# A change to a kernel

A Trainium2 kernel in raw Bass. Each change is traced through the code before it is run; then its result is given, and at the end why.

## The inputs

From the reference program:

~~~python
D_MODEL = 1024
BATCH = 1
SEQ = 2048
DEPTH = 2
DEC_BATCH = 1
DEC_SEQ = 64
PAST_LEN = 1024
CHUNK = 64
Q_BLOCK = 128
EPS = 1e-6
ROPE_BASE = 10000.0
MLA_HEADS = 8
QK_NOPE = 64
QK_ROPE = 32
V_HEAD = 64
Q_LORA = 384
KV_LORA = 256
M_HEADS = 4
M_DK = 64
M_DV = 128
G_HEADS = 8
G_DK = 128
G_DV = 128
CONV_W = 4
MIX_A = MLA_HEADS * V_HEAD + M_HEADS * M_DV
MIX_C = G_HEADS * G_DV
G_CONV_CH = 2 * G_HEADS * G_DK + G_HEADS * G_DV
IN_A_SIZES = (Q_LORA, KV_LORA, QK_ROPE, M_HEADS * M_DK, M_HEADS * M_DK, M_HEADS * M_DV,
              M_HEADS, M_HEADS, M_HEADS * M_DV, MIX_A)
IN_C_SIZES = (G_CONV_CH, G_HEADS, G_HEADS, MIX_C)
IN_A_DIM = sum(IN_A_SIZES)
IN_C_DIM = sum(IN_C_SIZES)
kernel_name = 'hybrid_mla_mlstm_gdn_stream_step'
~~~

The reference program's inputs, by name, type and shape:

~~~text
x_prompt: float32 [1, 2048, 1024]
x_sample: float32 [1, 64, 1024]
c_prompt: float32 [1, 1024]
c_sample: float32 [1, 1024]
cache_kv_latent: float32 [1, 1024, 256]
cache_k_rope: float32 [1, 1024, 32]
state_mlstm_C: float32 [1, 4, 64, 128]
state_mlstm_n: float32 [1, 4, 64]
state_mlstm_m: float32 [1, 4]
state_gdn_S: float32 [1, 8, 128, 128]
state_gdn_conv: float32 [1, 3, 3072]
a_w_ada: float32 [1024, 3072]
a_b_ada: float32 [3072]
a_g_norm: float32 [1024]
a_w_in: float32 [1024, 3240]
a_g_q_a: float32 [384]
a_w_q_b: float32 [384, 8, 96]
a_g_kv_a: float32 [256]
a_w_kv_b: float32 [256, 8, 128]
a_b_i: float32 [4]
a_b_f: float32 [4]
a_g_out: float32 [4, 128]
a_w_out: float32 [1024, 1024]
c_w_ada: float32 [1024, 3072]
c_b_ada: float32 [3072]
c_g_norm: float32 [1024]
c_w_in: float32 [1024, 4112]
c_w_conv: float32 [4, 3072]
c_a_log: float32 [8]
c_dt_bias: float32 [8]
c_g_out: float32 [128]
c_w_out: float32 [1024, 1024]
g_final: float32 [1024]
~~~

## The kernel

This version passes the check below. Parts that the changes do not touch are left out, as marked.

~~~python
from contextlib import ExitStack
import concourse.bass as bass
from concourse import mybir
F32 = mybir.dt.float32
ALU = mybir.AluOpType
ACT = mybir.ActivationFunctionType
AXX = mybir.AxisListType.X
P = 128
D = 1024
SEQ = 2048
DEC = 64
PAST = 1024
KD = D // P
# ... lines 14 to 18 left out
DQ = DN + DR
# ... lines 20 to 23 left out
C_Q, C_KV, C_MQ, C_MV, C_G, C_MO, C_Z, W_A = 0, 384, 672, 1184, 1696, 1704, 2216, 3240
W_C = GC + 2 * GH + GH * GD
# ... lines 26 to 31 left out
class Chain:
    def __init__(self, eng, sem, per_round=0):
        self.eng, self.sem, self.n, self.base, self.k = eng, sem, per_round, 0, 0
    def round(self, t):
        assert self.k in (0, self.n), (self.k, self.n)
        self.base, self.k = t * self.n, 0
    def link(self, ins):
        self.k += 1
        ins.then_inc(self.sem, 1)
        self.eng.wait_ge(self.sem, self.base + self.k)
def later(count):
    return not isinstance(count, int) or count > 0
def tile_rounds(eng, body):
    for t in range(2):
        body(t, t, 0, t + 1)
    with eng.Fori(1, NT // 2 - 1) as i:
        for u in range(2):
            body(i * 2 + u, u, i, i * 2 + u + 1)
# ... lines 50 to 108 stand in the diff
        def sb(name, shape):
            return ctx.enter_context(nc.sbuf_tensor(name, shape, F32))
# ... lines 111 to 117 stand in the diff
            ("consts_in", "vec_in", "bcast_in", "cols_done", "cols_out", "silu_t", "silu_done", "own", "zeroed"))
        block = ctx.enter_context(nc.Block())
        @block.sync
        def _(sp):
            sp.dma_start(K["cs"][:, :, :], io["cos_sin"].rearrange("p (t c) -> p t c", c=DR)).then_inc(consts_in, 16)
            sp.dma_start(K["consts"][:, :, :], io["consts"].rearrange("p (c n) -> p c n", n=P)).then_inc(consts_in, 16)
            at = 0
            for name, n in (("c_prompt", 8), ("c_sample", 8), ("a_b_ada", 24), ("a_g_norm", 8), ("a_g_q_a", 3),
                            ("c_b_ada", 24), ("c_g_norm", 8)):
                src = io[name]
                src = src.rearrange("a (r p) -> (a r) p", p=P) if len(src.shape) == 2 else \
                    src.rearrange("(r p) -> r p", p=P)
# ... lines 130 to 136 stand in the diff
                              ("g_gout", "c_g_out"), ("a_log", "c_a_log"),
                              ("dt_b", "c_dt_bias")):
                src = io[name]
                if len(src.shape) == 2:
                    src = src.rearrange("a b -> (a b)")
                act.dma_start(K[dst], src.partition_broadcast(P)).then_inc(bcast_in, 16)
            act.wait_ge(cols_out, 1)
            nc.scalar.activation(tc[:, :], K["cols"][:, 0:16], ACT.Tanh, scale=0.5).then_inc(silu_t, 1)
            act.wait_ge(bcast_in, 16 * 7)
            mod.store(act, sc["gate"])
        @block.tensor
        def _(pe):
            ident = K["consts"][:, 0, :]
            pe.wait_ge(consts_in, 32)
            pe.wait_ge(vec_in, 16 * 8)
# ... lines 152 to 158 stand in the diff
            dve.wait_ge(cols_done, 2)
            nc.vector.tensor_copy(K["cols"][:, :], ps_vec[:, 0:83]).then_inc(cols_out, 1)
            ch.link(nc.vector.tensor_copy(K["wconv"][:, :], ps_vec[:, 128:224]))
# ... lines 162 to 168 stand in the diff
            nc.gpsimd.memset(K["abb"][:, :, :], 0.0).then_inc(zeroed, 1)
            nc.gpsimd.memset(K["expo"][:, :], -0.5).then_inc(zeroed, 1)
            pool.wait_ge(zeroed, 3)
def load_wkv(sp, io, wk, wv, loaded):
    w = io["a_w_kv_b"]
    for k in range(2):
        for dst, c0 in ((wk, 0), (wv, DN)):
            sp.dma_start(dst[:, k, :].rearrange("p (h d) -> p h d", d=DN),
                         w[k * P:(k + 1) * P, :, c0:c0 + DN]).then_inc(loaded, 16)
def project_a(nc, io, sc, K):
    with ExitStack() as ctx:
        def sb(name, shape):
            return ctx.enter_context(nc.sbuf_tensor("a_" + name, shape, F32))
        def sem(name):
            return nc.alloc_semaphore("a_" + name)
        w_in = sb("w_in", [P, KD, W_A])
# ... lines 185 to 187 left out
        x = [sb(f"x{u}", [P, D]) for u in range(2)]
        xn = sb("xn", [P, D])
        hT = [sb(f"hT{u}", [P, KD, P]) for u in range(2)]
        junk = sb("junk", [P, D])
# ... lines 192 to 205 left out
        pst = [ctx.enter_context(nc.psum_tensor(f"a_pst{i}", [P, 4, P], F32)) for i in range(2)]
        psp = [ctx.enter_context(nc.psum_tensor(f"a_psp{i}", [P, 512], F32)) for i in range(2)]
        bank = [ctx.enter_context(nc.psum_tensor(f"a_bank{i}", [P, 512], F32)) for i in range(4)]
# ... lines 209 to 227 left out
        block = ctx.enter_context(nc.Block())
        @block.sync
        def _(sp):
            names = list(PARTS)
            for name, (c0, c1) in PARTS.items():
# ... lines 233 to 237 left out
                sp.dma_start(w_in[:, :, c0:c1], io["a_w_in"][:, c0:c1].rearrange("(k p) n -> p k n", p=P)).then_inc(part_in[name], 16)
            def store(t, u, i, nxt):
                n = rows(t)
                sp.wait_ge(lat_scaled, t + 1)
                out = io["p_kv"][bass.ds(t * P, P), :] if n == P else io["s_kv"]
                sp.dma_start(out, ckr[:n, 0:KVL]).then_inc(st_c, 16)
                b, c = slot("mv", t)
                sp.wait_ge(freed[b], c)
                sp.dma_start(sc["ym"][bass.ds(t * P, n), 0:S_G], ym[:n, :]).then_inc(st_y, 16)
                b, c = slot("v", t)
                sp.wait_ge(freed[b], c)
                sp.wait_ge(roped, t + 1)
                out = io["p_kr"][bass.ds(t * P, P), :] if n == P else io["s_kr"]
                sp.dma_start(out, qf[:n, H, DN:]).then_inc(st_r, 16)
                sp.dma_start(sc["v"][bass.ds(t * P, n), :], v[:n, :]).then_inc(st_v, 16)
                sp.wait_ge(gates_out, t + 1)
                sp.dma_start(sc["ym"][bass.ds(t * P, n), S_G:S_W], gt[:n, :]).then_inc(st_g, 16)
            tile_rounds(sp, store)
# ... lines 256 to 279 left out
        def _(pe):
            def turn_x(t):
                n = rows(t)
                pe.wait_ge(x_scaled, t + 1)
                for k in range(KD):
# ... lines 285 to 292 left out
            def proj(t, u, name, c0, w):
                n = rows(t)
                o, done = claim(name, t)
                for k in range(KD):
                    mm = nc.tensor.matmul(o[:n, 0:w], hT[u][:, k, :n], w_in[:, k, c0:c0 + w],
                                          start=(k == 0), stop=(k == KD - 1))
# ... lines 299 to 357 left out
        def _(act):
            ch = Chain(act, act_own, 1)
            def square_x(t, u, i):
                n = rows(t)
                act.wait_ge(x_in[u], 16 * (i + 1))
                nc.scalar.activation(junk[:n, :], x[u][:n, :], ACT.Square, scale=float(D) ** -0.5,
                                     accum_out=xs[:n, 0:1]).then_inc(x_squared, 1)
                act.wait_ge(x_squared, t + 1)
            def turned_x(t, u):
                n = rows(t)
                s = PROMPT if n == P else SAMPLE
                for k in range(KD):
                    if k % 4 == 0:
                        act.wait_ge(xT_done, 2 * t + 1 + k // 4)
                    ins = nc.scalar.activation(hT[u][:, k, :n], pst[k // 4][:, k % 4, :n], ACT.Identity,
                                               bias=K["shift"][:, 0, k, s:s + 1], scale=K["scale"][:, 0, k, s:s + 1])
# ... lines 374 to 381 left out
            def body(t, u, i, nxt):
                n = rows(t)
                ch.round(t)
                if nxt is not None:
                    square_x(nxt, 1 - u, i + u)
                for name, src, width, col in (("qa", qa, QL, 0), ("ckr", ckr, KVL, 1)):
                    b, c = slot(name, t)
                    act.wait_ge(freed[b], c)
                    ins = nc.scalar.activation(junk[:n, 0:width], src[:n, 0:width], ACT.Square,
                                               scale=float(width) ** -0.5, accum_out=ls[:n, col:col + 1])
# ... lines 392 to 406 left out
                nc.scalar.activation(tz[:n, 0, :], o[:n, :], ACT.Tanh, scale=0.5).then_inc(free, 1)
                o, free = take("z0", t)
                nc.scalar.activation(tz[:n, 1, :], o[:n, :], ACT.Tanh, scale=0.5).then_inc(z_tanh, 1)
                for half in range(2):
                    o, free = take(f"q{half}", t)
                    nc.scalar.activation(qf[:n, half * 4:half * 4 + 4, :],
                                         o[:n, 0:384].rearrange("p (h d) -> p h d", d=DQ), ACT.Copy,
                                         scale=float(DQ) ** -0.5).then_inc(free, 1)
# ... lines 415 to 419 left out
                nc.scalar.activation(tz[:n, 2, :], o[:n, :], ACT.Tanh, scale=0.5).then_inc(z_tanh, 1)
# ... lines 421 to 434 left out
        def _(dve):
            ch = Chain(dve, dve_own, 14)
            def scale_x(t, u):
                n = rows(t)
                dve.wait_ge(x_squared, t + 1)
                nc.vector.tensor_scalar(xs[:n, 1:2], xs[:n, 0:1], EPS, None, ALU.add).then_inc(x_mean, 1)
# ... lines 441 to 449 left out
            def body(t, u, i, nxt):
                n = rows(t)
                ch.round(t)
# ... lines 453 to 461 left out
                nc.vector.tensor_scalar(ls[:n, 2:4], ls[:n, 0:2], EPS, None, ALU.add).then_inc(lat_mean, 1)
# ... lines 463 to 467 left out
                nc.vector.tensor_tensor(K["mif"][:n, bass.ds(t, 1), :].rearrange("p a g -> p (a g)"),
                                        o[:n, 0:8], K["b_if"][:n, :], ALU.add).then_inc(free, 1)
# ... lines 470 to 480 left out
                ch.link(nc.vector.tensor_scalar(tz[:n, 0:2, :], tz[:n, 0:2, :], 1.0, 0.5, ALU.add, ALU.mult))
# ... lines 482 to 500 left out
                nc.vector.tensor_tensor(x2, rt[:n, 2], rt[:n, 3], ALU.add).then_inc(roped, 1)
# ... lines 502 to 508 left out
                ch.link(nc.vector.tensor_scalar(tz[:n, 2, :], tz[:n, 2, :], 1.0, 0.5, ALU.add, ALU.mult))
# ... lines 510 to 518 left out
def project_past(nc, io, sc, K):
    with ExitStack() as ctx:
        def sb(name, shape):
            return ctx.enter_context(nc.sbuf_tensor("b_" + name, shape, F32))
        def sem(name):
            return nc.alloc_semaphore("b_" + name)
        wk = sb("wk", [P, 2, H * DN])
        wv = sb("wv", [P, 2, H * DV])
        c = sb("c", [P, NP, KVL])
        kr = sb("kr", [P, NP, DR])
# ... lines 529 to 535 stand in the diff
                             "st_v", "st_k", "own"))
        ident = K["consts"][:, 0, :]
        block = ctx.enter_context(nc.Block())
        @block.sync
        def _(sp):
            load_wkv(sp, io, wk, wv, w_in)
            sp.dma_start(c[:, :, :], io["cache_kv_latent"].rearrange("(t p) c -> p t c", p=P)).then_inc(c_in, 16)
            sp.dma_start(kr[:, :, :], io["cache_k_rope"].rearrange("(t p) c -> p t c", p=P)).then_inc(c_in, 16)
# ... lines 544 to 551 left out
        def _(pe):
            pe.wait_ge(w_in, 64)
            pe.wait_ge(c_in, 32)
            for t in range(NP):
# ... lines 556 to 561 left out
                nc.tensor.transpose(psr[:DR, 0:P], kr[:, t, :], ident).then_inc(turned, 1)
                pe.wait_ge(turned_out, t + 1)
                for k in range(2):
                    mm = nc.tensor.matmul(psv[:, :], cT[:, k, :], wv[:, k, :], start=(k == 0), stop=(k == 1))
                mm.then_inc(v_done, 1)
                for hp in range(4):
                    for k in range(2):
# ... lines 569 to 584 stand in the diff
            for t in range(NP):
                ch.round(t)
                dve.wait_ge(turned, t + 1)
                nc.vector.tensor_copy(cT[:, :, :], pst[:, 0:256].rearrange("p (k n) -> p k n", n=P)).then_inc(turned_out, 1)
                cols = slice(t * P, (t + 1) * P)
                ch.link(nc.vector.tensor_copy(kT[DN:DQ, :, cols], psr[:DR, 0:P].unsqueeze(1).broadcast_to([DR, H, P])))
                dve.wait_ge(k_done, t + 1)
# ... lines 592 to 598 stand in the diff
            return ctx.enter_context(nc.sbuf_tensor("c_" + name, shape, F32))
        def sem(name):
            return nc.alloc_semaphore("c_" + name)
        HALF = 8
        kT = sb("kT", [DQ, H, SEQ + DEC])
        v = sb("v", [P, NT + 1, H * DV])
        q = [sb(f"q{u}", [DQ, H, P]) for u in range(2)]
# ... lines 606 to 614 left out
        ps = ctx.enter_context(nc.psum_tensor("c_ps", [P, SEQ], F32))
        pst = [ctx.enter_context(nc.psum_tensor(f"c_pst{i}", [P, 4, P], F32)) for i in range(2)]
        pso = [ctx.enter_context(nc.psum_tensor(f"c_pso{i}", [P, 4, P], F32)) for i in range(2)]
# ... lines 618 to 625 left out
        turned = sem("turned")
# ... lines 627 to 666 left out
        block = ctx.enter_context(nc.Block())
# ... lines 668 to 716 left out
        def _(pe):
            def scores(s):
# ... lines 719 to 726 left out
                for i in range(pieces[t]):
# ... lines 728 to 730 left out
                    for a in range(c0, c1, 512):
                        b = min(a + 512, c1)
                        o = place[s, i] * HALF * P + a - c0
                        mm = nc.tensor.matmul(ps[:n, o:o + b - a], q[k % 2][:, h, :n],
                                              kT[:, h, col0[t] + a:col0[t] + b], start=True, stop=True)
                    mm.then_inc(scored, 1)
            def turn(s, g):
# ... lines 738 to 746 left out
                mm.then_inc(turned, 1)
# ... lines 748 to 795 left out
        def copy_turned(eng, copy, s, g):
# ... lines 797 to 799 left out
            eng.wait_ge(turned, c)
# ... lines 801 to 806 left out
        def _(act):
            def copy(out, src):
                return nc.scalar.activation(out, src, ACT.Copy)
            for s in STEPS:
                mine = copies(s - 1, 1) if 1 <= s <= N else []
                for i in range(2):
                    if i < len(mine):
                        copy_turned(act, copy, s - 1, mine[i])
                    if s < N and i < pieces[head(s)[0]]:
                        t, h = head(s)
                        n = rows(t)
                        if i == 0:
                            act.wait_ge(row_max, s + 1)
                            if s >= 2:
                                act.wait_ge(turned, last_group(s - 2))
                        c0, c1 = i * HALF * P, min((i + 1) * HALF * P, keys[t])
                        o = place[s, i] * HALF * P
                        nc.scalar.activation(prob[s % 2][:n, c0:c1], ps[:n, o:o + c1 - c0], ACT.Exp,
# ... lines 825 to 834 left out
        def _(dve):
            ch = Chain(dve, den_own)
            for s in STEPS:
                if s < N:
                    t, h = head(s)
                    n = rows(t)
                    for i in range(pieces[t]):
# ... lines 842 to 844 left out
                        if t != TS and i == pieces[t] - 1:
                            d = o + c1 - c0 - P
                            nc.vector.tensor_tensor(ps[:, d:d + P], ps[:, d:d + P], diag, ALU.add).then_inc(masked, 1)
                            dve.wait_ge(masked, mask_no[s])
                        if pieces[t] == 1:
                            nc.vector.tensor_reduce(negmax[:n, s % 2:s % 2 + 1], ps[:n, o:o + c1 - c0], AXX, ALU.max,
                                                    negate=True).then_inc(row_max, 1)
                        else:
                            nc.vector.tensor_reduce(part[:n, s % 2, i:i + 1], ps[:n, o:o + c1 - c0], AXX,
# ... lines 854 to 862 left out
                if s >= 12 and s == H * k + 12:
                    t, u = order[k], k % 2
                    n = rows(t)
                    if pieces[t] == 2:
                        ch.link(nc.vector.tensor_tensor(sums[u][:n, :, 0], sums[u][:n, :, 0], sums[u][:n, :, 1],
                                                        ALU.add))
# ... lines 869 to 877 left out
def mlstm(nc, io, sc, K):
    with ExitStack() as ctx:
        def sb(name, shape):
            return ctx.enter_context(nc.sbuf_tensor("m_" + name, shape, F32))
        def sem(name):
            return nc.alloc_semaphore("m_" + name)
        w_out = sb("w_out", [P, KD, D])
        gate = sb("gate", [P, 2, D])
# ... lines 886 to 888 left out
        mix = [sb(f"mix{u}", [P, D]) for u in range(2)]
        x = [sb(f"x{u}", [P, D]) for u in range(2)]
        xo = sb("xo", [P, D])
# ... lines 892 to 914 left out
        mixT = sb("mixT", [P, KD, P])
        bank = [ctx.enter_context(nc.psum_tensor(f"m_bank{i}", [P, 512], F32)) for i in range(8)]
        filled = [sem(f"filled{b}") for b in range(8)]
        freed = [sem(f"freed{b}") for b in range(8)]
        w_in, init_in, init_set, init_own, g_cut, m_ready, e_ready, qw_ready, kw_ready = (
            sem(n) for n in ("w_in", "init_in", "init_set", "init_own", "g_cut", "m_ready", "e_ready", "qw_ready",
# ... lines 921 to 926 left out
        ident, upto, after, negm, ones = (K["consts"][:, j, :] for j in (0, 1, 2, 4, 6))
        eye4 = K["consts"][0:MH, 0, 0:MH]
        def at(name, t):
            last = isinstance(t, int) and t == TS
            first = isinstance(t, int) and t == 0
            return {"qk": (0, 2 * t + 1), "numA": (0, 2 * t + 2), "numB": (1, 2 * t + 1), "mixT0": (1, 2 * t + 2),
                    "CA": (2, t + 1), "CB": (3, t + 1),
                    "gT": (4, 1 if first else 3 * t), "D": (4, 2 if first else 3 * t + 1),
# ... lines 935 to 943 left out
        def take(eng, name, t):
            b, c = at(name, t)
            eng.wait_ge(filled[b], c)
            return bank[b], freed[b]
        def used(eng, name, t):
            b, c = at(name, t)
            eng.wait_ge(freed[b], c)
        def by_head(ap, n, width=P):
            return ap.rearrange("p (h n) -> p h n", n=width)[:, :, :n]
        block = ctx.enter_context(nc.Block())
        @block.sync
        def _(sp):
            sp.dma_start(w_out[:, :, :], io["a_w_out"].rearrange("(k p) n -> p k n", p=P)).then_inc(w_in, 16)
            for s in range(2):
                sp.dma_start(gate[:, s, :], sc["gate"][s, 0, :].partition_broadcast(P)).then_inc(w_in, 16)
# ... lines 959 to 991 left out
            with nc.allow_non_contiguous_dma(reason="normalisers and maxima, 512 values"):
                for s, pre in enumerate("ps"):
                    sp.dma_start(io[pre + "_C"].rearrange("h k v -> k h v"), C[s][:, :, 0:MV]).then_inc(out_stored, 16)
                    sp.dma_start(io[pre + "_n"].rearrange("h k -> k h").unsqueeze(2), C[s][:, :, MV:]).then_inc(out_stored, 16)
                    last = mrow[1][:, P - 1:P] if s == PROMPT else mrow[0][:, DEC - 1:DEC]
                    sp.dma_start(io[pre + "_m"].rearrange("a h -> h a"), last).then_inc(out_stored, 16)
# ... lines 998 to 1019 left out
        def _(pe):
# ... lines 1021 to 1045 left out
            def project(t, half):
# ... lines 1047 to 1050 left out
                for k in range(KD):
                    mm = nc.tensor.matmul(o[:n, :], mixT[:, k, :n], w_out[:, k, half * 512:(half + 1) * 512],
                                          start=(k == 0), stop=(k == KD - 1))
# ... lines 1054 to 1057 left out
            def body(t, u, i, nxt):
# ... lines 1059 to 1061 left out
                o, done = claim(pe, "D", t)
# ... lines 1063 to 1082 left out
                if isinstance(t, int) and t == 1:
                    pe.wait_ge(w_in, 48)
# ... lines 1085 to 1128 left out
        def _(act):
            act.wait_ge(lf_e, 1)
            nc.scalar.activation(lt[:, :, :], lt[:, :, :], ACT.Exp, scale=-1.0).then_inc(lf_l, 1)
            act.wait_ge(lf_l, 1)
            nc.scalar.activation(lt[:, :, :], lt[:, :, :], ACT.Ln, bias=1.0).then_inc(lf_l, 1)
            def split_heads(dst, o, n, free, scale=1.0):
                nc.scalar.activation(dst[:, 0:MH:2, :n], by_head(o[0:MK, 0:2 * P], n), ACT.Copy, scale=scale)
                nc.scalar.activation(dst[:, 1:MH:2, :n], by_head(o[MK:P, 0:2 * P], n), ACT.Copy,
                                     scale=scale).then_inc(free, 1)
            def copies(t, u):
                n = rows(t)
                for name, dst, scale in (("qT", qT, 1.0), ("kT", kT, MK ** -0.5)):
                    o, free = take(act, name, t)
                    split_heads(dst, o, n, free, scale)
# ... lines 1143 to 1148 left out
            def body(t, u, i, nxt):
# ... lines 1150 to 1154 left out
                used(act, "D", t)
# ... lines 1156 to 1165 left out
        def _(dve):
            ch = Chain(dve, init_own)
# ... lines 1168 to 1175 left out
            prep = Chain(dve, lf_ready, 4)
            own = Chain(dve, dve_own, 10)
# ... lines 1178 to 1181 left out
            def maxima(t, u):
                n = rows(t)
                prep.round(t)
# ... lines 1185 to 1190 left out
                prep.link(nc.vector.tensor_tensor_scan(mrow[u][:, :n], grow[:, 1, :n], grow[:, 0, :n], prev,
                                                       ALU.add, ALU.max))
# ... lines 1193 to 1198 left out
            def residual(t, u, half):
# ... lines 1200 to 1205 left out
                nc.vector.tensor_tensor(xo[:n, c], o[:n, :], gate[:n, s, c], ALU.mult).then_inc(free, 1)
                used(dve, f"y{half}", t)
                ins = nc.vector.tensor_tensor(xo[:n, c], xo[:n, c], x[u][:n, c], ALU.add)
                if half == 0:
                    own.link(ins)
# ... lines 1211 to 1215 left out
            def body(t, u, i, nxt):
# ... lines 1217 to 1219 left out
                own.round(t)
                o, free = take(dve, "D", t)
                nc.vector.tensor_tensor(e[:n, :, :n], by_head(o[:n, :], n),
                                        negm[:n, :n].unsqueeze(1).broadcast_to([n, MH, n]), ALU.add).then_inc(free, 1)
# ... lines 1224 to 1237 left out
                if isinstance(t, int) and t == 1:
                    dve.wait_ge(w_in, 48)
                if first:
                    own.link(nc.vector.tensor_copy(dn[:, 0:1], negm[:, 0:1]))
# ... lines 1242 to 1245 left out
                for half in range(2):
                    o = num[half][0][:n, 0:2 * (MV + 1)].rearrange("p (h v) -> p h v", v=MV + 1)
                    own.link(nc.vector.tensor_copy(dn[:n, 2 * half:2 * half + 2], o[:, :, MV]))
                own.link(nc.vector.scalar_tensor_tensor(dn[:n, 0:4], dn[:n, 0:4], -1.0, dn[:n, 0:4], ALU.mult, ALU.max))
                own.link(nc.vector.tensor_tensor(dn[:n, 0:4], dn[:n, 0:4], ex[u][:n, 12:16], ALU.max))
                own.link(nc.vector.reciprocal(dn[:n, 4:8], dn[:n, 0:4]))
# ... lines 1252 to 1257 left out
                own.link(nc.vector.tensor_tensor(hq[:n, :, :], hm[:n, :, :], hm[:n, :, :], ALU.mult))
                own.link(nc.vector.tensor_reduce(ms[:n, 0:4], hq[:n, :, :], AXX, ALU.add))
                nc.vector.tensor_scalar(ms[:n, 4:8], ms[:n, 0:4], 1.0 / MV, EPS, ALU.mult, ALU.add).then_inc(h_mean, 1)
                dve.wait_ge(h_rstd, t + 1)
                own.link(nc.vector.tensor_tensor(hm[:n, :, :], hm[:n, :, :],
# ... lines 1263 to 1267 left out
                own.link(nc.vector.tensor_tensor(C[s][:, :, :], C[s][:, :, :],
                                                 ex[u][0:MK, 8:12].unsqueeze(2).broadcast_to([MK, MH, MV + 1]), ALU.mult))
                nc.vector.tensor_tensor(C[s][:, 0:2, :], C[s][:, 0:2, :],
                                        oA[0:MK, 0:2 * (MV + 1)].rearrange("p (h v) -> p h v", v=MV + 1), ALU.add).then_inc(freeA, 1)
                oB, freeB = take(dve, "CB", t)
                nc.vector.tensor_tensor(C[s][:, 2:4, :], C[s][:, 2:4, :],
                                        oB[0:MK, 0:2 * (MV + 1)].rearrange("p (h v) -> p h v", v=MV + 1), ALU.add).then_inc(freeB, 1)
            tile_rounds(dve, body)
            own.round(NT + 1)
            residual(TS, 0, 0)
            residual(TS, 0, 1)
def project_c(nc, io, sc, K):
    with ExitStack() as ctx:
        def sb(name, shape):
            return ctx.enter_context(nc.sbuf_tensor("d_" + name, shape, F32))
        def sem(name):
            return nc.alloc_semaphore("d_" + name)
        NB = GC // P
        W = 4 * P
        w_in = sb("w_in", [P, KD, W_C])
        x = sb("x", [P, D])
        xn = sb("xn", [P, D])
        xs = sb("xs", [P, 3])
        junk = sb("junk", [P, P])
        hT = [sb(f"hT{u}", [P, KD, W]) for u in range(2)]
# ... lines 1293 to 1302 left out
        pst = [ctx.enter_context(nc.psum_tensor(f"d_pst{i}", [P, 4, P], F32)) for i in range(2)]
        bank = [ctx.enter_context(nc.psum_tensor(f"d_bank{i}", [P, 512], F32)) for i in range(3)]
        tok = [ctx.enter_context(nc.psum_tensor(f"d_tok{i}", [P, 4, P], F32)) for i in range(2)]
        psc = ctx.enter_context(nc.psum_tensor("d_psc", [P, 512], F32))
        filled = [sem(f"filled{b}") for b in range(3)]
        freed = [sem(f"freed{b}") for b in range(3)]
        turned = [sem(f"turned{b}") for b in range(2)]
# ... lines 1310 to 1313 left out
        (headed, tailed, convolved, tanhed, silu_done, squared, q_mean, q_rstd, z_tanh, own, act_own) = (
            sem(n) for n in ("headed", "tailed", "convolved", "tanhed", "silu_done", "squared", "q_mean", "q_rstd",
                             "z_tanh", "own", "act_own"))
# ... lines 1317 to 1322 left out
        w_sem = [sem(f"w_in{j}") for j in range(len(parts))]
        ROUNDS = [[TS]] + [list(range(r, r + 4)) for r in range(0, NT, 4)]
        xtiles = [t for r in ROUNDS for t in r]
        class Item:
            def __init__(self, kind, r, a=0, b=0):
                self.kind, self.r, self.a, self.b = kind, r, a, b
                self.n = DEC if r == 0 else P
                self.tiles = len(ROUNDS[r]) if r is not None else 0
                self.w = self.n * self.tiles
# ... lines 1332 to 1382 left out
        block = ctx.enter_context(nc.Block())
        @block.sync
        def _(sp):
            sp.dma_start(prow[:, :], io["state_gdn_conv"].rearrange("j (b p) -> (j b) p", p=P)).then_inc(past_in, 16)
            for j, (c0, c1) in enumerate(parts):
                if j >= 2:
                    sp.wait_ge(w_sem[j - 2], 16)
                sp.dma_start(w_in[:, :, c0:c1], io["c_w_in"][:, c0:c1].rearrange("(k p) n -> p k n", p=P)).then_inc(w_sem[j], 16)
            for w in work:
                if w.kind == "z":
                    row = ROUNDS[w.r][w.a] * P
                    sp.wait_ge(freed[w.bank], w.held)
                    sp.dma_start(sc["z"][row:row + w.n, w.b * 512:(w.b + 1) * 512], zo[:w.n, :]).then_inc(st_z, 16)
# ... lines 1396 to 1440 left out
        def _(pe):
            pe.wait_ge(past_in, 16)
            nc.tensor.transpose(psc[:, 0:3 * NB], prow[:, :], ident[0:3 * NB, 0:3 * NB]).then_inc(pastT, 1)
            for w in work:
# ... lines 1445 to 1451 left out
                if w.kind == "x":
                    pe.wait_ge(x_scaled, w.k + 1)
                    for k in range(KD):
# ... lines 1455 to 1459 left out
                elif w.kind == "block":
                    if w.a == 0:
                        pe.wait_ge(hT_done, 2 * rounds_x[w.r])
                    for k in range(KD):
                        mm = nc.tensor.matmul(o[:, 0:w.w], w_in[:, k, w.a * P:(w.a + 1) * P], hT[w.r % 2][:, k, 0:w.w],
                                              start=(k == 0), stop=(k == KD - 1))
                    mm.then_inc(filled[w.bank], 1)
                elif w.kind in ("z", "ab"):
                    c0, width = (GC + 16 + w.b * 512, 512) if w.kind == "z" else (GC, 16)
                    for k in range(KD):
                        mm = nc.tensor.matmul(o[:n, 0:width], hT[w.r % 2][:, k, w.a * P:w.a * P + n],
                                              w_in[:, k, c0:c0 + width], start=(k == 0), stop=(k == KD - 1))
                    mm.then_inc(filled[w.bank], 1)
                elif w.kind == "turn":
# ... lines 1474 to 1479 left out
                    mm.then_inc(turned[u], 1)
# ... lines 1481 to 1487 left out
        def _(act):
            ch = Chain(act, act_own)
            tails = 0
            for w in work:
                n = w.n
                if w.kind == "norm":
# ... lines 1494 to 1496 left out
                    nc.scalar.activation(xn[:n, :], x[:n, :], ACT.Square, scale=float(D) ** -0.5,
                                         accum_out=xs[:n, 0:1]).then_inc(x_squared, 1)
                    act.wait_ge(x_squared, w.k + 1)
                elif w.kind == "x":
                    s = SAMPLE if w.r == 0 else PROMPT
                    for k in range(KD):
                        if k % 4 == 0:
                            act.wait_ge(xT_done, 2 * w.k + 1 + k // 4)
                        ins = nc.scalar.activation(hT[w.r % 2][:, k, w.a * P:w.a * P + n], pst[k // 4][:, k % 4, :n],
                                                   ACT.Identity, bias=K["shift"][:, 1, k, s:s + 1],
                                                   scale=K["scale"][:, 1, k, s:s + 1])
# ... lines 1508 to 1520 left out
                elif w.kind == "z":
# ... lines 1522 to 1525 left out
                    nc.scalar.activation(tz[:n, :], bank[w.bank][:n, :], ACT.Tanh, scale=0.5).then_inc(z_tanh, 1)
                elif w.kind == "turn":
                    u = w.k % 2
                    act.wait_ge(turned[u], w.k // 2 + 1)
# ... lines 1530 to 1554 left out
        def _(dve):
            ch = Chain(dve, own)
# ... lines 1557 to 1560 left out
            for w in work:
                n = w.n
                if w.kind == "norm":
                    dve.wait_ge(x_squared, w.k + 1)
                    nc.vector.tensor_scalar(xs[:n, 1:2], xs[:n, 0:1], EPS, None, ALU.add).then_inc(x_mean, 1)
# ... lines 1566 to 1569 left out
                elif w.kind == "block":
# ... lines 1571 to 1577 left out
                    for j in range(1, CW):
                        ins = nc.vector.scalar_tensor_tensor(cv[:, 0:w.w], xb[u][:, j:j + w.w], tap[j],
                                                             cv[:, 0:w.w], ALU.mult, ALU.add)
# ... lines 1581 to 1584 left out
                    if w.k >= 2:
                        dve.wait_ge(turned[u], w.k // 2)
                    nc.vector.scalar_tensor_tensor(sl[u][:, 0:w.w], th[:, 0:w.w], 1.0, cv[:, 0:w.w],
                                                   ALU.add, ALU.mult).then_inc(silu_done, 1)
                elif w.kind == "turn" and w.a < 2 * GH:
                    u, m = w.k % 2, w.tiles
                    dve.wait_ge(squared, w.q + 1)
                    nc.vector.tensor_scalar(ss[:n, 4:4 + m], ss[:n, 0:m], EPS, float(GD) if w.a < GH else 1.0,
                                            ALU.add, ALU.mult).then_inc(q_mean, 1)
# ... lines 1594 to 1609 left out
def deltanet(nc, io, sc, K):
    with ExitStack() as ctx:
        def sb(name, shape):
            return ctx.enter_context(nc.sbuf_tensor("g_" + name, shape, F32))
        def sem(name):
            return nc.alloc_semaphore("g_" + name)
        w_out = sb("w_out", [P, KD, D])
        gate = sb("gate", [P, 2, D])
# ... lines 1618 to 1640 left out
        (w_in, state_in, state_set, out_stored, own, par_d, par_a) = (
            sem(n) for n in ("w_in", "state_in", "state_set", "out_stored", "own", "par_d", "par_a"))
# ... lines 1643 to 1672 left out
        def take(eng, name, t):
            b, c = at(name, t)
            eng.wait_ge(filled[b], c)
            return bank[b], freed[b]
        def used(eng, name, t):
            b, c = at(name, t)
            eng.wait_ge(freed[b], c)
# ... lines 1680 to 1683 left out
        def state_is(eng, t, c):
            if isinstance(t, int) and t == TS:
                eng.wait_ge(state_in, 16)
            elif isinstance(t, int) and t == 0:
                eng.wait_ge(state_set, 1)
# ... lines 1689 to 1692 left out
        def _(sp):
# ... lines 1694 to 1703 left out
            sp.dma_start(w_out[:, :, :], io["c_w_out"].rearrange("(k p) n -> p k n", p=P)).then_inc(w_in, 16)
            for s in range(2):
                sp.dma_start(gate[:, s, :], sc["gate"][s, 1, :].partition_broadcast(P)).then_inc(w_in, 16)
            sp.dma_start(g_fin[:, :], io["g_final"].partition_broadcast(P)).then_inc(w_in, 16)
# ... lines 1708 to 1725 left out
            for s, pre in enumerate("ps"):
                for c in GR:
                    used(sp, f"dS{c}", NT - 1 if s == PROMPT else TS)
                sp.dma_start(io[pre + "_S"].rearrange("h k v -> k h v"), S[s][:, :, :]).then_inc(out_stored, 16)
# ... lines 1730 to 1734 left out
        def _(pe):
# ... lines 1736 to 1753 left out
            def body(t, u, i, nxt):
# ... lines 1755 to 1779 left out
                    nc.tensor.matmul(view(o, n, n), const["after"][:n, :n], gm[:n, heads(c), :n],
                                     start=True, stop=True).then_inc(done, 1)
# ... lines 1782 to 1793 left out
                if isinstance(t, int) and t == 1:
                    pe.wait_ge(w_in, 64)
# ... lines 1796 to 1838 left out
        def _(act):
            nc.scalar.activation(ea[:, :], K["a_log"], ACT.Exp).then_inc(par_a, 1)
            act.wait_ge(par_d, 1)
            nc.scalar.activation(soft[:, :, :], soft[:, :, :], ACT.Exp, scale=-1.0).then_inc(par_a, 1)
            act.wait_ge(par_a, 2)
            nc.scalar.activation(soft[:, :, :], soft[:, :, :], ACT.Ln, bias=1.0).then_inc(par_a, 1)
            nc.scalar.activation(bt[:, :, :], K["abb"][:, :, GH:], ACT.Tanh, scale=0.5).then_inc(par_a, 1)
# ... lines 1846 to 1952 left out
        def _(dve):
# ... lines 1954 to 1962 left out
            nc.vector.tensor_scalar(bt[:, :, :], bt[:, :, :], 1.0, 0.5, ALU.add, ALU.mult).then_inc(par_d, 1)
# ... lines 1964 to 1966 left out
            def add_y(t, u, half):
# ... lines 1968 to 1973 left out
                nc.vector.tensor_tensor(yo[:n, w], o[:n, :], gate[:n, s, w], ALU.mult).then_inc(free, 1)
                used(dve, f"y{half}", t)
                nc.vector.tensor_tensor(x[u][:n, w], x[u][:n, w], yo[:n, w], ALU.add).then_inc(x2_ready, 1)
            def final(t, u):
                n = rows(t)
                dve.wait_ge(x2_squared, t + 1)
                nc.vector.tensor_scalar(fs[:n, 1:2], fs[:n, 0:1], EPS, None, ALU.add).then_inc(x2_mean, 1)
# ... lines 1981 to 1983 left out
            def body(t, u, i, nxt):
# ... lines 1985 to 1988 left out
                for c in GR:
# ... lines 1990 to 1996 left out
                    nc.vector.tensor_tensor(TT[:n, heads(c), :n], TT[:n, heads(c), :n],
                                            eye[:n, :, :n].broadcast_to([n, 4, n]), ALU.add).then_inc(t0_ready, 1)
# ... lines 1999 to 2006 left out
                if isinstance(t, int) and t == 1:
                    dve.wait_ge(w_in, 64)
                if not first:
                    add_y(t - 1, 1 - u, 0)
                for k in range(LL):
# ... lines 2012 to 2015 left out
                    for c in GR:
                        o, free = take(dve, f"X{k}{c}", t)
                        nc.vector.tensor_tensor(Y[:n, heads(c), :n], view(o, n, n), eye[:n, :, :n].broadcast_to([n, 4, n]),
                                                ALU.add).then_inc(free, 1)
# ... lines 2020 to 2031 left out
                for c in GR:
                    o, free = take(dve, f"dS{c}", t)
                    dve.wait_ge(sd_ready, 2 * t + c + 1)
                    nc.vector.tensor_tensor(S[s][:, heads(c), :], Sd[:, heads(c), :], view(o, P, P), ALU.add).then_inc(free, 1)
                    o, free = take(dve, f"AU{c}", t)
                    used(dve, f"QS{c}", t)
                    nc.vector.tensor_tensor(o_sb[:n, heads(c), :], o_sb[:n, heads(c), :], view(o, n, P), ALU.add).then_inc(free, 1)
# ... lines 2039 to 2044 left out
                nc.vector.tensor_scalar(ms[:n, GH:2 * GH], ms[:n, 0:GH], 1.0 / GD, EPS, ALU.mult, ALU.add).then_inc(o_mean, 1)
# ... lines 2046 to 2067 left out
        io[name] = io[name][0]
# ... lines 2069 to 2072 left out
        sc = {"ym": scratch("ym", (T, S_W)), "v": scratch("v", (T, H * DV)), "kT": scratch("kT", (DQ, H, T)),
              "qT": scratch("qT", (DQ, H, T)), "pv": scratch("pv", (PAST, H * DV)),
              "pkT": scratch("pkT", (DQ, H, PAST)), "x1": scratch("x1", (T, D)),
              "mix": scratch("mix", (T, D)), "qkv": scratch("qkv", (T, GC)), "z": scratch("z", (T, D)), "gate": scratch("gate", (2, 2, D))}
        K = {}
# ... lines 2078 to 2110 left out
    arrays, io = {}, {}
# ... lines 2112 to 2115 left out
        io[name] = nc.dram_tensor(f"in_{name}", a.shape, mybir.dt.from_np(a.dtype), kind="ExternalInput").ap()
    for name, shape in OUTPUTS:
        io[name] = nc.dram_tensor(f"out_{name}", shape, F32, kind="ExternalOutput").ap()
# ... lines 2119 to 2121 left out
~~~

## The check

Each version is built for the chip and then run in the instruction-level simulator with its race detector on. The run must end, and the outputs must be finite and agree with the reference within bounds. A version can fail by a data race, a semaphore race, a deadlock, NaN or inf, wrong values, a read of memory that it has not written, or a refusal by the build. The simulator fills memory that was never written with NaN and refuses most reads of bytes that still belong to an earlier tile. The race detector takes semaphore waits and drains, with what follows from them, as order. Queue order serves between TensorE's matmuls and transposes, except in the row-tile case below; on another engine it does not order a compute instruction's write after an earlier compute instruction's read, whatever the distance. It also counts as data races, when nothing orders them, two engines on one PSUM bank and 32-partition quadrant, reads included; two matmuls from different row tiles of one tiling mode into one bank and quadrant; and two Pool instructions in which different Q7 cores both read or both write the same 16 partitions, the cores being counted from each operand's start partition. A wait on an engine's compute instruction covers its earlier compute instructions. Most reads of SBUF or PSUM bytes last written under another tensor's name are refused, padding included.

## Change 1, to the kernel above

~~~diff
--- before.py
+++ after.py
@@ -50,59 +50,65 @@
     for t in range(NT - 2, NT + 1):
         body(t, t % 2, t // 2, t + 1 if t < TS else None)
 class Modulation:
-    def __init__(self, nc, ctx, K, pre, layer):
-        self.nc, self.K, self.layer = nc, K, layer
-        self.w = [ctx.enter_context(nc.sbuf_tensor(f"{pre}wada{j}", [P, KD, D], F32)) for j in range(3)]
-        self.row = ctx.enter_context(nc.sbuf_tensor(pre + "mod_row", [2, 2 * D], F32))
-        self.gate = ctx.enter_context(nc.sbuf_tensor(pre + "mod_gate", [2, D], F32))
-        self.mt = ctx.enter_context(nc.sbuf_tensor(pre + "mt", [P, 16, 2], F32))
-        self.ps = ctx.enter_context(nc.psum_tensor(pre + "ps_mod", [P, 512], F32))
-        self.ps_row = [ctx.enter_context(nc.psum_tensor(f"{pre}ps_row{i}", [P, 512], F32)) for i in range(3)]
-        self.w_in = [nc.alloc_semaphore(f"{pre}wada_in{j}") for j in range(3)]
+    def __init__(self, nc, ctx, K):
+        self.nc, self.K = nc, K
+        self.w = [ctx.enter_context(nc.sbuf_tensor(f"p0_wada{j}", [P, KD, D], F32)) for j in range(3)]
+        self.row = ctx.enter_context(nc.sbuf_tensor("p0_mod_row", [2, 2 * D], F32))
+        self.gate = ctx.enter_context(nc.sbuf_tensor("p0_mod_gate", [2, 2, D], F32))
+        self.mt = ctx.enter_context(nc.sbuf_tensor("p0_mt", [P, 16, 2], F32))
+        self.ps = ctx.enter_context(nc.psum_tensor("p0_ps_mod", [P, 512], F32))
+        self.ps_row = [ctx.enter_context(nc.psum_tensor(f"p0_ps_row{i}", [P, 512], F32)) for i in range(3)]
+        self.w_in = [nc.alloc_semaphore(f"p0_wada_in{j}") for j in range(3)]
         self.bias_in, self.row_done, self.row_out, self.turned, self.own, self.gate_stored = (
-            nc.alloc_semaphore(pre + n) for n in ("bias_in", "row_done", "row_out", "mod_turned", "mod_own", "gate_stored"))
-    def load(self, sp, w, b):
-        sp.dma_start(self.gate[:, :], b[2 * D:3 * D].partition_broadcast(2)).then_inc(self.bias_in, 16)
+            nc.alloc_semaphore("p0_" + n) for n in ("bias_in", "row_done", "row_out", "mod_turned", "mod_own", "gate_stored"))
+    def load(self, sp, w, b, layer):
+        sp.dma_start(self.gate[:, layer, :], b[2 * D:3 * D].partition_broadcast(2)).then_inc(self.bias_in, 16)
         for j in range(3):
+            if layer:
+                sp.wait_ge(self.row_done, 2 * j + 2)
             sp.dma_start(self.w[j][:, :, :], w[:, j * D:(j + 1) * D].rearrange("(k p) n -> p k n", p=P)).then_inc(self.w_in[j], 16)
     def store(self, eng, gate):
-        eng.wait_ge(self.row_out, 6)
-        eng.dma_start(gate[:, self.layer, :], self.gate[:, :]).then_inc(self.gate_stored, 16)
-        eng.wait_ge(self.gate_stored, 16)
-    def tensor(self, pe):
+        eng.wait_ge(self.row_out, 12)
+        for layer in range(2):
+            eng.dma_start(gate[:, layer, :], self.gate[:, layer, :]).then_inc(self.gate_stored, 16)
+        eng.wait_ge(self.gate_stored, 32)
+    def tensor(self, pe, layer):
         nc = self.nc
         for q in range(6):
-            pe.wait_ge(self.w_in[q // 2], 16)
-            if q >= 3:
-                pe.wait_ge(self.row_out, q - 2)
+            pe.wait_ge(self.w_in[q // 2], 16 * (layer + 1))
+            if 6 * layer + q >= 3:
+                pe.wait_ge(self.row_out, 6 * layer + q - 2)
             for k in range(KD):
                 mm = nc.tensor.matmul(self.ps_row[q % 3][0:2, :], self.K["silu_c"][:, k:16:KD],
                                       self.w[q // 2][:, k, q % 2 * 512:(q % 2 + 1) * 512],
                                       start=(k == 0), stop=(k == KD - 1))
             mm.then_inc(self.row_done, 1)
-        pe.wait_ge(self.row_out, 4)
+        pe.wait_ge(self.row_out, 6 * layer + 4)
+        if layer:
+            pe.wait_ge(self.own, 1)
         for b in range(16):
             mm = nc.tensor.transpose(self.ps[:, 2 * b:2 * b + 2], self.row[:, b * P:(b + 1) * P],
                                      self.K["consts"][0:2, 0, 0:2])
         mm.then_inc(self.turned, 1)
-    def vector(self, dve):
-        nc, K, ch, mt = self.nc, self.K, Chain(dve, self.own), self.mt
+    def vector(self, dve, layer):
+        nc, K, ch, mt = self.nc, self.K, Chain(dve, self.own, 4), self.mt
+        ch.round(layer)
         for q in range(6):
             o = self.ps_row[q % 3][0:2, :]
-            dve.wait_ge(self.row_done, q + 1)
+            dve.wait_ge(self.row_done, 6 * layer + q + 1)
             if q < 4:
                 nc.vector.tensor_copy(self.row[:, q * 512:(q + 1) * 512], o).then_inc(self.row_out, 1)
             else:
                 w = slice((q - 4) * 512, (q - 3) * 512)
-                dve.wait_ge(self.bias_in, 16)
-                nc.vector.tensor_tensor(self.gate[:, w], o, self.gate[:, w], ALU.add).then_inc(self.row_out, 1)
-        b0, g0 = ((16, 40), (51, 75))[self.layer]
-        dve.wait_ge(self.turned, 1)
+                dve.wait_ge(self.bias_in, 16 * (layer + 1))
+                nc.vector.tensor_tensor(self.gate[:, layer, w], o, self.gate[:, layer, w], ALU.add).then_inc(self.row_out, 1)
+        b0, g0 = ((16, 40), (51, 75))[layer]
+        dve.wait_ge(self.turned, layer + 1)
         ch.link(nc.vector.tensor_tensor(mt[:, :, :], self.ps[:, 0:32].rearrange("p (b s) -> p b s", s=2),
                                         K["cols"][:, b0:b0 + 16].unsqueeze(2).broadcast_to([P, 16, 2]), ALU.add))
-        ch.link(nc.vector.tensor_copy(K["shift"][:, self.layer, :, :], mt[:, 0:8, :]))
+        ch.link(nc.vector.tensor_copy(K["shift"][:, layer, :, :], mt[:, 0:8, :]))
         ch.link(nc.vector.tensor_scalar(mt[:, 8:16, :], mt[:, 8:16, :], 1.0, None, ALU.add))
-        ch.link(nc.vector.tensor_tensor(K["scale"][:, self.layer, :, :], mt[:, 8:16, :],
+        ch.link(nc.vector.tensor_tensor(K["scale"][:, layer, :, :], mt[:, 8:16, :],
                                         K["cols"][:, g0:g0 + 8].unsqueeze(2).broadcast_to([P, 8, 2]), ALU.mult))
 def setup(nc, io, sc, K):
     with ExitStack() as ctx:
@@ -111,7 +117,7 @@
         vec = sb("vec", [83, P])
         crow = sb("crow", [96, P])
         tc = sb("tc", [P, 16])
-        mod = Modulation(nc, ctx, K, "p0_", 0)
+        mod = Modulation(nc, ctx, K)
         ps_vec = ctx.enter_context(nc.psum_tensor("ps_vec", [P, 512], F32))
         consts_in, vec_in, bcast_in, cols_done, cols_out, silu_t, silu_done, own, zeroed = (
             nc.alloc_semaphore(f"p0_{n}") for n in
@@ -130,7 +136,8 @@
                 sp.dma_start(vec[at:at + n, :], src).then_inc(vec_in, 16)
                 at += n
             sp.dma_start(crow[:, :], io["c_w_conv"].rearrange("j (b p) -> (j b) p", p=P)).then_inc(vec_in, 16)
-            mod.load(sp, io["a_w_ada"], io["a_b_ada"])
+            mod.load(sp, io["a_w_ada"], io["a_b_ada"], 0)
+            mod.load(sp, io["c_w_ada"], io["c_b_ada"], 1)
         @block.scalar
         def _(act):
             for dst, name in (("g_kv", "a_g_kv_a"), ("g_mout", "a_g_out"), ("b_i", "a_b_i"), ("b_f", "a_b_f"),
@@ -152,7 +159,8 @@
             nc.tensor.transpose(ps_vec[:, 0:83], vec[:, :], ident[0:83, 0:83]).then_inc(cols_done, 1)
             nc.tensor.transpose(ps_vec[:, 128:224], crow[:, :], ident[0:96, 0:96]).then_inc(cols_done, 1)
             pe.wait_ge(silu_done, 1)
-            mod.tensor(pe)
+            for layer in range(2):
+                mod.tensor(pe, layer)
         @block.vector
         def _(dve):
             ch = Chain(dve, own)
@@ -162,7 +170,8 @@
             dve.wait_ge(silu_t, 1)
             ch.link(nc.vector.tensor_scalar(tc[:, :], tc[:, :], 1.0, 0.5, ALU.add, ALU.mult))
             nc.vector.tensor_tensor(K["silu_c"][:, :], tc[:, :], K["cols"][:, 0:16], ALU.mult).then_inc(silu_done, 1)
-            mod.vector(dve)
+            for layer in range(2):
+                mod.vector(dve, layer)
         @block.gpsimd
         def _(pool):
             nc.gpsimd.memset(K["mif"][:, :, :], 0.0).then_inc(zeroed, 1)
@@ -529,7 +538,6 @@
         cT = sb("cT", [P, 2, P])
         kT = sb("kT", [DQ, H, PAST])
         v = sb("v", [P, NP, H * DV])
-        mod = Modulation(nc, ctx, K, "b_", 1)
         pst, psr, psv, psk = (ctx.enter_context(nc.psum_tensor(f"b_ps{i}", [P, 512], F32)) for i in range(4))
         w_in, c_in, turned, turned_out, v_done, v_out, k_done, k_out, st_v, st_k, own = (
             sem(n) for n in ("w_in", "c_in", "turned", "turned_out", "v_done", "v_out", "k_done", "k_out",
@@ -569,16 +577,13 @@
                         mm = nc.tensor.matmul(psk[:, hp * P:(hp + 1) * P], wk[:, k, hp * P:(hp + 1) * P],
                                               cT[:, k, :], start=(k == 0), stop=(k == 1))
                 mm.then_inc(k_done, 1)
-            mod.tensor(pe)
         @block.scalar
         def _(act):
             act.wait_ge(w_in, 64)
             act.wait_ge(c_in, 32)
-            mod.load(act, io["c_w_ada"], io["c_b_ada"])
             for t in range(NP):
                 act.wait_ge(v_done, t + 1)
                 nc.scalar.activation(v[:, t, :], psv[:, :], ACT.Copy).then_inc(v_out, 1)
-            mod.store(act, sc["gate"])
         @block.vector
         def _(dve):
             ch = Chain(dve, own, 2)
@@ -592,7 +597,6 @@
                 o = psk[:, :].rearrange("p (h n) -> p h n", n=P)
                 ch.link(nc.vector.tensor_copy(kT[0:DN, 0:H:2, cols], o[0:DN]))
                 nc.vector.tensor_copy(kT[0:DN, 1:H:2, cols], o[DN:P]).then_inc(k_out, 1)
-            mod.vector(dve)
 def attend(nc, io, sc, K):
     with ExitStack() as ctx:
         def sb(name, shape):
~~~

### Trace

1. The hunks, in order.
- `Modulation.__init__` loses `layer`. `gate` grows to [2, 2, D], and every name takes the prefix `p0_`.
- `load` takes a layer. Its gate DMA fills `gate[:, layer, :]` on `bias_in`, and for layer 1 each weight DMA waits on `row_done`.
- `store` waits `row_out` 12 and issues two DMAs on `gate_stored`.
- `tensor` shifts the `w_in` and `row_out` counts by layer and adds a wait on `own`.
- `vector` uses a 4-link chain with `round(layer)`. It shifts the `row_done`, `bias_in` and `turned` counts.
- `setup` calls load, tensor and vector for both layers.
- `project_past` loses its Modulation, with the load, store, tensor and vector calls.

2. Space and names. `gate` goes from 4 KiB to 8 KiB a partition. `project_past` used to hold the same Modulation beside `K` and its own large tiles, while `setup` holds only `vec`, `crow` and `tc` beside it. PSUM in `setup` stays at 1 + 3 + 1 = 5 banks. `p0_mod_own` differs from `p0_own`. Nothing is refused here.

3. Weight buffer reuse. Does layer 1 overwrite `w[j]` while PE still reads it? SP waits `row_done >= 2*j+2`, which is 2, 4, 6 for j = 0, 1, 2. Chunks q = 2j and 2j+1 read `w[j]`, and the increment sits on each chunk's last matmul, so the second of them brings `row_done` to 2j+2. The reads are therefore over. PE had already waited `w_in[j] >= 16`, so the second DMA's increments start after that wait was met. The later wait for 32 needs both in full. `w_in` closes on both memory and semaphore.

4. PSUM rows. Global chunk g = 6*layer + q uses bank q % 3. For g = 2 there is no wait and a fresh bank. For g = 3 the wait is `row_out >= 1`, chunk 0 evacuated. For g = 6 (layer 1, q = 0) it is `row_out >= 4`, so chunk 3, the last user of bank 0, is out. For g = 11 it is 9, chunk 8 out of bank 2. DVE waits `row_done` g + 1, from 1 to 12. The banks are ordered both ways.

5. `row`, `ps` and `mt`. Could layer 1's first copy overwrite `row` before the layer 0 transposes have read it? DVE passed `turned >= 1` in layer 0 before starting layer 1, so those reads are complete. PE turns layer 1 after `row_out >= 10`, meaning chunks 6 to 9 are copied. It also waits `own >= 1`, the link on the op that read `ps`. Layer 1's first `mt` write follows the four linked waits of layer 0. `round(1)` gives base 4 on a fresh chain with k = 0, so the waits are 5 to 8 and the assertion holds.

6. Deadlock. SP's layer 1 loads need only layer 0 matmuls, which need layer 0 loads and DVE evacuations. PE at layer 1 needs `own` 1, which needs `turned` 1, already issued. ACT's store needs `row_out` 12. No cycle appears.

7. Columns. The `cols` order is 8, 8, 24, 8, 3, 24, 8, so `c_b_ada` starts at 51 and `c_g_norm` at 75. That matches `((16, 40), (51, 75))[layer]`. Values for layer 1 are the right ones.

8. The bias semaphore. The first line of `load` is `sp.dma_start(self.gate[:, layer, :], ...).then_inc(self.bias_in, 16)`, and the `if layer:` wait stands below it, inside the j loop. SP therefore issues: gate DMA for layer 0, three weight DMAs without a wait, then the gate DMA for layer 1, still without a wait. Only after that comes `wait_ge(self.row_done, 2)`. Both gate DMAs can be in flight together, each adding 16 to `bias_in`.

9. Who waits on it? In layer 0, at q = 4, DVE executes `dve.wait_ge(self.bias_in, 16)`. Does anything make layer 1's increments come after this wait is satisfied? SP has no wait on DVE or PE progress ahead of the second gate DMA, so nothing does. Is the first DMA's completion forced ahead of the second's by the shared SP queue? The Trainium skill's DMA page ("DMA: Bandwidth & Descriptors") says completion is not FIFO per issuing engine. It also says that two DMAs in flight sharing one semaphore can let a wait for the first be filled by the second's increments. That is exactly this shape: part of the 16 may come from the layer 1 transfer.

10. Consequence. After that wait DVE reads `gate[:, 0, w]` and writes it back, though the wait by itself does not show that layer 0's bias row has landed. At layer 1 the wait for 32 needs both DMAs in full and is sound. Large weight transfers before chunk 4 make the early pass improbable in time, but they order nothing on `bias_in`.

11. Contrast with other shared counts. `consts_in` is waited at 32 after two DMAs, `vec_in` at 128 after eight, `gate_stored` at 32 after two. All of those wait for the full total, so no partial value is ambiguous. Only `bias_in` at 16 is a partial wait with a second increment outstanding.

12. `store` and the removed block. The two gate stores read after `row_out >= 12`, which follows the last DVE write of chunk 11, and cover rows that `mlstm` and `deltanet` load later. In `project_past` the remaining ACT, PE and DVE loops keep their own waits; nothing in them used the removed semaphores.

13. Weighing. Buffers, banks, chains and columns close. The fault that stands is `bias_in >= 16` in layer 0, which increments from two unordered DMAs can meet whatever the schedule. The forecast is a semaphore race report.

Verdict before the run: it fails with a semaphore race (chance of passing: 6 in 100).

### Result

The version failed with a semaphore race.

~~~text
SemaphoreRace: DVE (I-268) waits for semaphore $103 p0_bias_in >= 16, which can be met by SP (I-62) (incremented it to 16) and also by SP (I-66) (incremented it to 32): on hardware the wait may pass after either.
~~~

## Trying a fix

Steps 8 to 10 found it: DVE (I-268) is the layer 0 wait on `p0_bias_in` for 16, and SP's I-62 and I-66 are the two gate loads. The wait must demand the full 32. Both loads are issued before SP's first wait, so 32 is always reachable.

~~~diff
--- before.py
+++ after.py
@@ -101,5 +101,5 @@
             else:
                 w = slice((q - 4) * 512, (q - 3) * 512)
-                dve.wait_ge(self.bias_in, 16 * (layer + 1))
+                dve.wait_ge(self.bias_in, 32)
                 nc.vector.tensor_tensor(self.gate[:, layer, w], o, self.gate[:, layer, w], ALU.add).then_inc(self.row_out, 1)
         b0, g0 = ((16, 40), (51, 75))[layer]
~~~

At 32 the wait needs every increment of both gate loads, so neither can stand in for the other and both rows have landed before DVE reads them. The new risk is a deadlock, but SP issues both loads ahead of `wait_ge(self.row_done, 2)`, so none arises. The `w_in` counts remain ordered through `row_done`. What remains is a fault the first report hid, in the bank or chain counts; steps 3 to 5 speak against it. Chance of passing: 94 in 100.

The patched version passed the check.

The run confirms the repair: 32 is the total of both gate loads, and SP's own `row_done` waits stand after them. It adds more order than needed and was not run on a chip: layer 0's chunk 4 now also waits for layer 1's gate row, so that overlap is given up. One `bias_in` semaphore per layer, in `__init__`, `load` and `vector`, would keep it.

## Why change 1 failed

A wait for part of a count proves a DMA's increments only when the uncounted increments are ordered after it, or after the increments that it counts. Here the second gate load's increments are ordered after neither. Before the change each `Modulation` had its own semaphore and one gate DMA. By the Trainium skill's DMA page a two-partition HWDGE transfer uses at most 2 engines and the sequencer writes the other 14 increments at once. Two could give 28 before any row lands, so the wait for 16 does not by itself keep DVE from adding to stale `gate[:, 0, w]`.

The trace in hindsight. The forecast was right, by the true cause. Step 8 decided it by placing the layer 1 gate DMA before the first `row_done` wait, and step 9 joined it to the partial wait for 16. The counts hold on recount: `row_done` waits 2, 4, 6; `row_out` waits 1, 4 and 9 at chunks 3, 6 and 11; column offsets 51 and 75; chain waits 5 to 8. The timing remark in step 10 is an estimate that no run shows. The report names no data race, and the patched version has none on `gate[:, 0, :]`, since 32 on `bias_in` means that both rows have landed. Its pass also supports steps 3 to 7, whose lines it leaves as they were.

To carry over. When a once-used loader is called twice on one semaphore, check that its second DMA is ordered after the first call's partial-count wait, or after the first DMA's completion. A wait placed lower in the loader does not hold back a DMA above it.
